# A change to a kernel

A Trainium2 kernel in Tile. Each change is traced through the code before it is run; then its result is given, and at the end why.

## The inputs

From the reference program:

~~~python
D_MODEL = 1024
BATCH = 1
SEQ = 256
DEPTH = 1
GRID_W = 64
CTX_LEN = 256
D_FOURIER = 512
F_GROUPS = 4
F_GROUP_DIM = D_FOURIER // F_GROUPS
D_RNN = 1024
RNN_HEADS = 8
RNN_BLOCK = D_RNN // RNN_HEADS
CONV_W = 4
CONV_LEFT = 2
LRU_C = 8.0
COL_R0 = D_FOURIER
COL_G0 = COL_R0 + D_RNN
COL_M0 = COL_G0 + D_RNN
D_IN = COL_M0 + 2 * D_MODEL
N_EXPERTS = 32
TOP_K = 4
D_EXPERT = 1024
SWIGLU_ALPHA = 1.702
SWIGLU_LIMIT = 7.0
MOE_BLOCK = 256
EPS = 1e-6
kernel_name = "hybrid_fnet_rglru_moe_dit_block"
_drawn_inputs = setup_inputs
def setup_inputs(seed: int = 0) -> dict:
    key = jax.random.key(seed)
    ks = jax.random.split(key, 32)
    f32 = jnp.float32
    nrm = lambda k, s, sc: jax.random.normal(k, s, f32) * sc
    u = jax.random.uniform(ks[16], (DEPTH, 2, D_RNN), f32, 0.9, 0.999)
    a0 = u ** (1.0 / LRU_C)
    lru_lambda = jnp.log(a0) - jnp.log1p(-a0)
    return {
        "x": nrm(ks[0], (BATCH, SEQ, D_MODEL), 1.0),
        "c": nrm(ks[1], (BATCH, D_MODEL), 1.0),
        "ctx": nrm(ks[2], (BATCH, CTX_LEN, D_MODEL), 1.0),
        "c_ctx": nrm(ks[3], (D_MODEL,), 1.0),
        "w_ada": nrm(ks[4], (DEPTH, D_MODEL, 6 * D_MODEL), 0.5 * D_MODEL ** -0.5),
        "b_ada": nrm(ks[5], (DEPTH, 6 * D_MODEL), 0.01),
        "norm1": 1.0 + nrm(ks[6], (DEPTH, D_MODEL), 0.02),
        "w_in": nrm(ks[7], (DEPTH, D_MODEL, D_IN), D_MODEL ** -0.5),
        "conv_w": nrm(ks[8], (DEPTH, CONV_W, D_RNN), CONV_W ** -0.5),
        "conv_b": nrm(ks[9], (DEPTH, D_RNN), 0.01),
        "gate_a_w": nrm(ks[10], (DEPTH, 2, RNN_HEADS, RNN_BLOCK, RNN_BLOCK), RNN_BLOCK ** -0.5),
        "gate_a_b": nrm(ks[11], (DEPTH, 2, D_RNN), 0.01),
        "gate_x_w": nrm(ks[12], (DEPTH, 2, RNN_HEADS, RNN_BLOCK, RNN_BLOCK), RNN_BLOCK ** -0.5),
        "gate_x_b": nrm(ks[13], (DEPTH, 2, D_RNN), 0.01),
        "lru_lambda": lru_lambda,
        "w_fourier": nrm(ks[14], (DEPTH, D_FOURIER, D_MODEL), D_FOURIER ** -0.5),
        "w_rnn": nrm(ks[15], (DEPTH, D_RNN, D_MODEL), D_RNN ** -0.5),
        "w_out": nrm(ks[17], (DEPTH, D_MODEL, D_MODEL), D_MODEL ** -0.5),
        "norm2": 1.0 + nrm(ks[18], (DEPTH, D_MODEL), 0.02),
        "w_router": nrm(ks[19], (DEPTH, D_MODEL, N_EXPERTS), D_MODEL ** -0.5),
        "b_router": nrm(ks[20], (DEPTH, N_EXPERTS), 0.01),
        "w_gu": nrm(ks[21], (DEPTH, N_EXPERTS, D_MODEL, 2 * D_EXPERT), D_MODEL ** -0.5),
        "b_gu": nrm(ks[22], (DEPTH, N_EXPERTS, 2 * D_EXPERT), 0.01),
        "w_down": nrm(ks[23], (DEPTH, N_EXPERTS, D_EXPERT, D_MODEL), D_EXPERT ** -0.5),
        "b_down": nrm(ks[24], (DEPTH, N_EXPERTS, D_MODEL), 0.01),
        "norm_f": 1.0 + nrm(ks[25], (D_MODEL,), 0.02),
    }
def setup_inputs(seed=0):
    import zlib
    import numpy as np
    out = dict(_drawn_inputs(seed))
    spreads = {}
    factors = {'norm1': 5.685,
     'conv_b': 3.313,
     'gate_a_b': 42.756,
     'gate_x_b': 33.135,
     'norm2': 13.02,
     'b_router': 31.158,
     'b_gu': 46.303,
     'b_down': 193.925,
     'norm_f': 22.294}
    for name, (base, spread) in spreads.items():
        noise = np.random.default_rng([zlib.crc32(name.encode()), seed]).standard_normal(out[name].shape)
        drawn = base * np.exp(spread * noise) if base else spread * noise
        out[name] = __import__('jax').numpy.asarray(drawn.astype(out[name].dtype))
    for name, factor in factors.items():
        out[name] = (out[name] * factor).astype(out[name].dtype)
    return out
~~~

## The kernel

This version passes the check below. Parts that the changes do not touch are left out, as marked.

~~~python
import math
from contextlib import ExitStack
import numpy as np
import concourse.bass as bass
import concourse.tile as tile
from concourse import mybir
from concourse._compat import with_exitstack
import concourse._compat as _compat
def _quiet(msg, *args, **kwargs):
    pass
_compat.warn_once_per_call_stack = _quiet
_compat.log.warn_once_per_call_stack = _quiet
F32 = mybir.dt.float32
F32R = mybir.dt.float32r
BF = mybir.dt.bfloat16
I32 = mybir.dt.int32
U32 = mybir.dt.uint32
AF = mybir.ActivationFunctionType
OP = mybir.AluOpType
AX = mybir.AxisListType
ET = mybir.EngineType
P = 128
T = 256
D = 1024
KD = D // P
DF = 512
NE = 32
TOPK = 4
FE = 1024
CAP = 64
SUB = 32
BOTH = 3 * SUB
EPS = 1e-6
ALPHA = 1.702
LIMIT = 7.0
SLOT = 2048
NSLOT = 19
NT2K = 8
CW = 256
LAST = NE
FIRST = 2
BIG = 3e38
LA = 4
WIDTH = 10
LAG = 0.0
ROOM = 3.59
SLACK = 1.55
SPARE = 0
ORDER = "a g0 a R1 a g1 four0 a a M0 four1 R2 g2 G3 G2 g3 a M4 G1 a R3 a g4 M1 g5 G0 M6 a M5 a f0 M2 a g6 g7 M7 M3 a f1 f2 r0 a f3 r1 a a r2 r3 o0 o1 a o2 o3"
KEEP = "179751691773701935118751"
BIAS = 8
HEAD = "ada0 R0 ada1 ada2 ada3 F0 ada4 F1 ada5 ada6 ada7"
STEPS = "p0 s0 l0 R0 p1 n0 s1 l1 p2 s2 l2 F0 p3 mR01 s3 mR02 l3 p4 mF02 F1 s4 mR03 mF03 l4 p5 mR04 s5 p6 mF14 l5 s6 p7 mF05 l6 mF15 s7 mR06 mF06 l7 mF07 mF17 mR07"
SPLIT = {"R0": "APVP", "F0": "VPVP", "F1": "APVP"}
WARM = 10
HEAD_END = 62.0
STEP = {"R": 5.85, "F": 2.95, "g": 2.85, "G": 2.95, "M": 2.95, "f": 2.95, "r": 2.95, "o": 2.95, "four": 2.0, "ada": 1.05}
def order_of(text):
    n = 0
    for w in text.split():
        if w == "a":
            yield "ada", n
            n += 1
        else:
            yield w.rstrip("0123456789"), int(w[-1])
S_C, S_CC, S_N1, S_N2, S_CW, S_CB, S_GA, S_GX, S_LAM, S_END = 0, 8, 16, 24, 32, 64, 72, 88, 104, 120
C_ID, C_UT, C_IO, C_END = 0, 128, 256, 512
B_CH, B_END = 512, 768
N_C = T // 2 + 1
@with_exitstack
def block_kernel(ctx: ExitStack, tc: tile.TileContext, x, cx, small, b_ada, w_ada0, w_ada, w_in, gate_w,
                 w_f, w_r, w_o, w_rt, b_rt, w_gu, b_gu, w_dn, b_dn, nf, c_a, c_b, out):
    nc = tc.nc
    V, S, G, PE = nc.vector, nc.scalar, nc.gpsimd, nc.tensor
    per = ctx.enter_context(tc.tile_pool(name="per", bufs=1))
    tmp = ctx.enter_context(tc.tile_pool(name="tmp", bufs=1))
    rng = ctx.enter_context(tc.tile_pool(name="rng", bufs=NSLOT))
    psp = ctx.enter_context(tc.tile_pool(name="psp", bufs=8, space=bass.MemoryType.PSUM))
    ctx.enter_context(tc.manual_schedule())
    def bank():
        return psp.tile([P, 512], F32, name="bank")
    def t2k(dt=F32):
        return tmp.tile([P, 512], dt, name="t2k", bufs=NT2K)
    def extra(name, shape=(P, 8 * 67)):
        return tmp.tile(list(shape), F32, name=name)
    def square_sum(src, acc):
        junk = tmp.tile([P, src.shape[-1]], BF, name="t2k", bufs=NT2K)
        S.activation(junk, src, AF.Square, accum_out=acc)
    now = [0.0]
    tf = {"A": 0.0, "V": 0.0, "P": 0.0, "D": 0.0}
    at = {}
    def book(e, cost, after=0.0):
        tf[e] = max(tf[e], now[0], after) + cost
        return tf[e]
    def least(after=0.0, **cost):
        return min(cost, key=lambda e: max(tf[e], now[0], after) + cost[e])
    free = [NSLOT]
    held = {}
    todo = []
    def slot(name, dt=F32):
        assert free[0] > 0, name
        free[0] -= 1
        t = rng.tile([P, SLOT], dt, name="slot")
        held[name] = t
        return t
    def drop(*names):
        for name in names:
            del held[name]
            free[0] += 1
    def load(name, src, a):
        t = slot(name)
        if a == 0:
            nc.sync.dma_start(out=t[:src.shape[0], :src.shape[1]], in_=src)
        else:
            nc.sync.dma_start(out=t.rearrange("p (a f) -> p a f", a=a) if a > 1 else t, in_=src)
        at[name] = book("D", 2.6, now[0] + 1.5) + 2.0
    def pump(keep=0):
        while todo and free[0] > keep:
            load(*todo.pop(0))
    def get(name, a):
        while name not in held:
            load(*todo.pop(0))
        return held[name].rearrange("p (a f) -> p a f", a=a)
# ... lines 124 to 155 left out
    sm = t2k()[:S_END, :P]
    nc.sync.dma_start(out=sm, in_=small)
    ca = per.tile([P, C_END], F32, name="ca")
    nc.sync.dma_start(out=ca, in_=c_a)
    ident = ca[:, C_ID:C_ID + P]
    before = ca[:, C_UT:C_UT + P]
    iota1 = ca[:, C_IO:C_IO + T]
    xs = per.tile([P, 2, D], F32, name="xs")
    hc = slot("hc").rearrange("p (t d) -> p t d", t=2)
    hx = slot("hx").rearrange("p (t d) -> p t d", t=2)
    for a, src in ((xs, x), (hc, cx)):
        for t in range(2):
            nc.sync.dma_start(out=a[:, t], in_=src[t * P:(t + 1) * P])
    b0 = t2k()[:2 * KD, :P]
    nc.sync.dma_start(out=b0, in_=b_ada[0:4].rearrange("a (b f) -> (a b) f", f=P))
    tf["D"] = 8.0
    pump(10)
    def ada_bias(g):
        b4 = t2k()[:4]
        nc.sync.dma_start(out=b4, in_=b_ada[4 * g:4 * g + 4])
        return b4
    def hilo(hi, lo, src, n, after=0.0):
        ca, cv = 0.2 + 0.00083 * n, 0.05 + 0.00074 * n
        if least(after, A=ca, V=cv) == "A":
# ... lines 180 to 185 left out
        if least(t, V=cv, P=cp + LAG) == "V":
# ... lines 187 to 190 left out
    def mm3(p, l, r, start, stop):
        PE.matmul(p, lhsT=l[0], rhs=r[0], start=start, stop=False, skip_group_check=True)
        PE.matmul(p, lhsT=l[0], rhs=r[1], start=False, stop=False, skip_group_check=True)
        PE.matmul(p, lhsT=l[1], rhs=r[0], start=False, stop=stop, skip_group_check=True)
    pt = bank()
    PE.transpose(pt[:, :S_END], sm, ident[:S_END, :S_END])
    smT = per.tile([P, S_END], F32, name="smT")
    V.tensor_copy(smT, pt[:, :S_END])
    sg = tmp.tile([P, 16], F32, name="sg")
    S.activation(sg, smT[:, S_C:S_C + 16], AF.Sigmoid)
    sil = tmp.tile([P, KD, 32], F32, name="ct")
# ... lines 202 to 204 left out
    def rstd_of(ss, n):
        v = tmp.tile([P, 4, 4], F32, name="rs", bufs=3)[:, :, :n]
        V.tensor_scalar(v[:, 0], ss, 0.25 / D, 0.25 * EPS, op0=OP.mult, op1=OP.add)
        S.activation(v[:, 1], v[:, 0], AF.Sqrt)
        V.reciprocal(v[:, 2], v[:, 1])
        for t in range(n):
            V.scalar_tensor_tensor(v[:, 3, t:t + 1], v[:, 2, t:t + 1], v[:, 0, t:t + 1], v[:, 1, t:t + 1],
                                   op0=OP.mult, op1=OP.add)
        V.reciprocal(v[:, 3], v[:, 3])
        return v[:, 3]
    lam = smT[:, S_LAM:S_END]
    sp = per.tile([P, 2, 16], F32, name="sp")
    lw = tmp.tile([P, 4, 16], F32, name="lw")
    def decay():
        G.tensor_scalar(lw[:, 0], lam, -1.0, None, op0=OP.mult)
        V.tensor_tensor(lw[:, 1], lam, lw[:, 0], op=OP.min)
        S.activation(lw[:, 1], lw[:, 1], AF.Exp)
        G.tensor_scalar(lw[:, 2], lw[:, 1], 2.0, None, op0=OP.add)
        V.reciprocal(lw[:, 2], lw[:, 2])
        G.tensor_mul(lw[:, 1], lw[:, 1], lw[:, 2])
        G.tensor_mul(lw[:, 2], lw[:, 1], lw[:, 1])
        G.tensor_scalar(lw[:, 3], lw[:, 2], 1.0 / 19, 1.0 / 17, op0=OP.mult, op1=OP.add)
        for j in (15, 13, 11, 9, 7, 5, 3, 1):
            G.tensor_mul(lw[:, 3], lw[:, 3], lw[:, 2])
            G.tensor_scalar(lw[:, 3], lw[:, 3], 1.0 / j, None, op0=OP.add)
        G.tensor_mul(lw[:, 3], lw[:, 3], lw[:, 1])
        G.tensor_scalar(lw[:, 3], lw[:, 3], 16.0, None, op0=OP.mult)
        G.tensor_scalar(lw[:, 0], lw[:, 0], 0.0, 8.0, op0=OP.max, op1=OP.mult)
        G.tensor_add(sp[:, 1], lw[:, 3], lw[:, 0])
        G.tensor_scalar(sp[:, 0], sp[:, 1], 0.5, None, op0=OP.mult)
        G.tensor_scalar(sp[:, 1], sp[:, 1], -1.0, None, op0=OP.mult)
    decay()
    ss = tmp.tile([P, 4], F32, name="ss", bufs=2)
    S.activation(sg[:, 0:1], sg[:, 0:1], AF.Sqrt)
    for i, src in enumerate((xs[:, 0], xs[:, 1], hc[:, 0], hc[:, 1])):
        if i % 2:
            V.scalar_tensor_tensor(hx[:, 1], src, 1.0, src, op0=OP.mult, op1=OP.mult, accum_out=ss[:, i:i + 1])
# ... lines 242 to 244 left out
    def normed(o):
        for t in range(2):
            S.activation(hx[:, t, o], xs[:, t, o], AF.Copy, scale=rs[:, t:t + 1])
        for t in range(2):
            V.tensor_scalar(hc[:, t, o], hc[:, t, o], rs[:, 2 + t:3 + t], None, op0=OP.mult)
    normed(slice(0, 2 * P))
    def ada_step(p, n, k):
        w = get(f"ada{n}", 4)
        for j in range(4):
            PE.matmul(p[32 * j:32 * j + 32], lhsT=sil[:, k, :], rhs=w[:, j], start=k == 0, stop=False,
                      skip_group_check=True)
        drop(f"ada{n}")
    def ada_end(p, b4, m):
        for j in range(4):
            PE.matmul(p[32 * j:32 * j + 32], lhsT=ident[0:4, j:j + 1].to_broadcast([4, 32]), rhs=b4,
                      start=False, stop=True, skip_group_check=True)
        S.activation(m, p, AF.Copy)
        return m
    def ada_cols(m):
        p = bank()
        for c in range(4):
            PE.transpose(p[:, c * P:(c + 1) * P], m[:, c * P:(c + 1) * P], ident)
        return p.rearrange("p (c v j r) -> p c v j r", c=4, v=2, j=2)
    def ada_row(m, j, dst, scale=1.0):
        p = bank()
        PE.matmul(p, lhsT=ident[:, 32 * j:32 * j + 1].to_broadcast([P, P]), rhs=m, start=True, stop=True)
        S.activation(dst, p, AF.Copy, scale=scale)
    sp_of, bk_of = {}, {}
    def split_half(it, j):
# ... lines 274 to 279 left out
        else:
            raw, key, last = get(f"{n}{c}", KD)[:, 4 * j:4 * j + 4], f"{n}{c}", j
        t = slot(f"{n}{c}s{j}", F32R).rearrange("p (s k f) -> p s k f", s=2, k=4)
        at[it, j] = hilo(t[:, 0], t[:, 1], raw, D, at.get(key, 0.0))
        if n == "f":
# ... lines 285 to 288 left out
    def hparts(k, i, o=0, n=T):
        return [h[:, k, o:o + n] for h in hT[i]]
    def pe_R(c, ks):
        if ks[0] == 0:
            bk_of["R", c] = [bank(), bank()]
        for k in ks:
            t = sp_of[("R", c), k // 4]
            for i in range(2):
                for a in range(2):
                    mm3(bk_of["R", c][i][:, a * T:(a + 1) * T], [t[:, s, k % 4, i * P:(i + 1) * P] for s in range(2)],
                        hparts(k, a), k == 0 and a == 0, k == KD - 1)
    def pe_w(it, j, acts):
        if j == 0:
            bk_of[it] = bank()
        t = sp_of[it, j]
        for k in range(4 * j, 4 * j + 4):
            for i in range(2):
                mm3(bk_of[it][:, i * T:(i + 1) * T], [t[:, s, k % 4, i * P:(i + 1) * P] for s in range(2)], acts(k),
                    k == 0 and i == 0, k == KD - 1)
    def pe_t(it, ks, acts):
        if ks[0] == 0:
            bk_of[it] = bank()
        for k in ks:
            t = sp_of[it, k // 4]
            for i in range(2):
                mm3(bk_of[it][:, i * T:(i + 1) * T], acts(k, i), [t[:, s, k % 4] for s in range(2)],
                    k == 0 and i == 0, k == KD - 1)
    def pe_f(it, j):
        if j == 0:
            bk_of[it] = bank()
        t = sp_of[it, 0]
        for g in range(4):
            mm3(bk_of[it][:, j * T:(j + 1) * T], [t[:, s, g, j * P:(j + 1) * P] for s in range(2)],
                [yTs[:, s, g] for s in range(2)], g == 0 and j == 0, g == 3)
    def two(p):
        return p.rearrange("p (a t) -> p a t", a=2)
    Z, U, A, L, GP, PG = {}, {}, {}, {}, {}, {}
    yl = None
    def tap(j, h):
        return smT[:, S_CW + j * KD + h:S_CW + j * KD + h + 1]
    def conv_z(c):
        ub = per.tile([P, 2, 512], F32, name="row")
        for i in range(2):
            h, p = 2 * c + i, bk_of["R", c][i]
            z = Z[h] = extra(f"b{h % 4}").rearrange("p (r l) -> p r l", r=8)
            U[h] = ub[:, i]
            S.activation(z[:, :, 2:66], p.rearrange("p (r l) -> p r l", r=8), AF.Copy)
# ... lines 336 to 342 left out
    def conv_u(h):
        e = V
        at["u", h] = book("V", 3.8, at["z", h])
        z, u = Z.pop(h), U[h]
        e.tensor_copy(z[:, 1:4, 0:2], z[:, 0:3, 64:66])
        e.tensor_copy(z[:, 0:3, 66:67], z[:, 1:4, 2:3])
        uu = u.rearrange("p (r l) -> p r l", r=8)
        e.tensor_scalar(uu, z[:, :, 0:64], tap(0, h), smT[:, S_CB + h:S_CB + h + 1], op0=OP.mult, op1=OP.add)
        for j in (1, 2, 3):
            e.scalar_tensor_tensor(uu, z[:, :, j:j + 64], tap(j, h), uu, op0=OP.mult, op1=OP.add)
    def gate_split(h):
        gw, us = [t2k(F32R), t2k(F32R)], [t2k(F32R), t2k(F32R)]
        key = f"gates{h // 4}"
        t = hilo(gw[0], gw[1], get(key, 4)[:, h % 4], 512, at[key])
        if h % 4 == 3:
            drop(key)
        at[("g", h), 0] = max(t, hilo(us[0], us[1], U[h], 512, at["u", h]))
        GP[h] = gw, us
    def pe_gates(h):
        gw, us = GP.pop(h)
        PG[h] = []
        for d in range(2):
            for i in range(2):
                p = bank()
                o = (2 * i + d) * P
                mm3(p, [g[:, o:o + P] for g in gw], us, True, True)
                PG[h].append(p)
    def lru_gates(h):
        if h % 2 == 0:
            L["a"] = slot(f"La{h}").rearrange("p (h d t) -> p h d t", h=2, d=2)
        A[h] = L["a"][:, h % 2]
        l = L[h] = slot(f"L{h}").rearrange("p (a d t) -> p a d t", a=2, d=2)
        for d in range(2):
            for i, s0 in ((0, S_GA), (1, S_GX)):
                c = s0 + d * KD + h
                S.activation(l[:, i, d], PG[h][2 * d + i], AF.Sigmoid, bias=smT[:, c:c + 1])
                t = book("A", 0.7 if d or i else 2.0)
            at["t", h] = book("P", 1.55, t)
            G.tensor_mul(l[:, 1, d], l[:, 1, d], U[h])
    def lru_decay(h):
        l = L[h]
        for d in range(2):
            c = d * KD + h
            S.activation(A[h][:, d], l[:, 0, d], AF.Exp, scale=sp[:, 1, c:c + 1])
            S.activation(l[:, 0, d], l[:, 0, d], AF.Tanh, scale=sp[:, 0, c:c + 1])
            at["d", h] = book("A", 1.45 if d or h % 2 else 2.7)
            V.scalar_tensor_tensor(l[:, 1, d], A[h][:, d], 1.0, l[:, 1, d], op0=OP.add, op1=OP.mult)
            at["b", h, d] = book("V", 1.06, at["d", h])
    def lru_sqrt(c):
        for h in (2 * c, 2 * c + 1):
            S.activation(L[h][:, 0], L[h][:, 0], AF.Sqrt)
            at["s", h] = book("A", 1.05 if h % 2 else 2.35)
    def lru_scan(h, d):
        l = L[h]
        V.tensor_mul(l[:, 0, d], l[:, 0, d], l[:, 1, d])
        a, b, y = A[h][:, d], l[:, 0, d], l[:, 1, d]
        if d == 0:
            V.tensor_tensor_scan(y, a, b, 0.0, op0=OP.mult, op1=OP.add)
        else:
            V.tensor_tensor_scan(y[:, T - 1::-1], a[:, T - 1::-1], b[:, T - 1::-1], 0.0, op0=OP.mult, op1=OP.add)
            V.tensor_tensor_scan(y[:, 2 * T - 1:T - 1:-1], a[:, 2 * T - 1:T - 1:-1], b[:, 2 * T - 1:T - 1:-1],
                                 y[:, 0:1], op0=OP.mult, op1=OP.add)
        at["sc", h, d] = book("V", 2.75 if d else 3.55, max(at["s", h], at["b", h, d]))
    def lru_out(h):
        nonlocal yl
        l = L[h]
        if yl is None:
            yl = slot("yl").rearrange("p (k t) -> p k t", k=KD)
        e, n, cost = (V, "V", 0.42) if least(V=0.42, P=1.1) == "V" else (G, "P", 1.1)
        at["y", h] = book(n, cost, at["sc", h, 1])
        e.tensor_add(yl[:, h], l[:, 1, 0, T:], l[:, 1, 1, T:])
        drop(f"L{h}")
        if h % 2:
            drop(f"La{h - 1}")
    az = []
    def fourier(i):
        nonlocal yTs
        if i == 0:
            for g in range(4):
# ... lines 422 to 432 left out
            return
        yTs = slot("yT", F32R).rearrange("p (s g t) -> p s g t", s=2, g=4)
        for g in range(4):
            if g % 2 == 0:
# ... lines 437 to 450 left out
        drop("ft")
    gl, yTs, ysp, ms = None, None, [], []
    mg, there = {}, set()
    def merge_slot(i):
        if i not in mg:
            mg[i] = slot(f"mg{i}").rearrange("p (k t) -> p k t", k=KD)
        return mg[i]
    n_gl = 0
    ft = zf = None
    units, pending = [], []
    def add(level, needs, engines, f, *args):
        units.append((level, len(at) + len(units), needs, engines, f, args))
        units.sort(key=lambda u: u[0])
    def slots_of(f):
        return 2 if f is ys_part and not ysp else 1 if f is lru_out and yl is None else 0
    def run_unit(force=False):
        for u in units:
            if all(k in at and (force or at[k] <= now[0] + SLACK) for k in u[2]) \
                    and (force or min(tf[e] for e in u[3]) < now[0] + ROOM and free[0] >= slots_of(u[4])):
                units.remove(u)
                u[4](*u[5])
                return True
        return False
    ada_p, ada_b = {}, {}
    g1b = None
    mod2 = per.tile([P, 2, KD], F32, name="mod2")
    wrt = tmp.tile([P, KD, NE], F32, name="gw")
    ss2 = tmp.tile([P, 2, 4], F32, name="ss2")
    pl = []
    def tokens(k, t):
        return hparts(k, 1, t * P, P)
    def x_half(k):
        return hparts(k, 1)
    def pre(it, j):
        n, c = it
        if n == "g":
            gate_split(c)
        elif n in w_of or n == "f":
            split_half(it, j)
    def mid(it, j):
# ... lines 491 to 497 left out
        elif n in "GM":
# ... lines 499 to 509 left out
        elif n == "ada":
# ... lines 511 to 515 left out
            if k == KD - 1:
                m = per.tile([P, 512], F32, name="m2") if g == 2 else t2k()
                ada_b[g] = ada_end(ada_p[g], ada_b[g], m)
                done_ada[g] = True
        if n == "f":
            if j:
                drop(f"f{c}s0")
        elif n in w_of:
            drop(f"{n}{c}s{j}")
    def ys_part(q):
        nonlocal ysp
        if not ysp:
            ysp = [slot(f"ys{s}", F32R).rearrange("p (k t) -> p k t", k=KD) for s in range(2)]
        o = slice(4 * q, 4 * q + 4)
        e, n, cost = (V, "V", 1.2) if least(V=1.2, P=2.3) == "V" else (G, "P", 2.3)
        e.tensor_mul(gl[:, o], gl[:, o], yl[:, o])
        at["ys", q] = hilo(ysp[0][:, o], ysp[1][:, o], gl[:, o], D, book(n, cost))
        if q:
            drop("gl", "yl")
    def post(it, j):
        nonlocal gl, ms, g1b, n_gl
        n, c = it
        banks[0] -= {"R": 2, "g": 4}.get(n, 1) * (j == 1 or n == "g") if n not in ("ada", "four") else n == "ada" and c % 8 == 7
# ... lines 539 to 545 left out
        elif n == "G" and j:
            if gl is None:
                gl = slot("gl").rearrange("p (k t) -> p k t", k=KD)
            V.tensor_copy(gl[:, 2 * c:2 * c + 2], two(bk_of[it]))
            book("V", 0.7)
# ... lines 551 to 592 left out
        elif n == "r" and j:
            if not ms:
                ms = [slot(f"ms{s}", F32R).rearrange("p (k t) -> p k t", k=KD) for s in range(2)]
            o = slice(2 * c, 2 * c + 2)
            V.scalar_tensor_tensor(mg[1][:, o], mg[1][:, o], 1.0, two(bk_of[it]), op0=OP.add, op1=OP.mult)
# ... lines 598 to 621 left out
    ones = per.tile([P, P], F32, name="ones")
    V.memset(ones, 1.0)
    lb = per.tile([P, NE], F32, name="lb")
    bt = per.tile([3 * NE, 2 * FE], BF, name="bt")
    sel = per.tile([3 * NE, NE], BF, name="sel")
    brt = per.tile([1, NE], F32, name="brt")
    iota0 = per.tile([P, NE], F32, name="iota0")
    V.tensor_scalar(iota0, iota1[:, :NE], -1.0, None, op0=OP.add)
    def bias_load():
        raw = slot("bias")
        at["bias"] = book("D", 2.5) + 2.0
        for g in range(3):
            nc.sync.dma_start(out=raw[g * NE:(g + 1) * NE], in_=b_gu)
        V.tensor_add(sel, ident[:3 * NE, :NE], ident[:3 * NE, NE:2 * NE])
        V.tensor_add(sel, sel, ident[:3 * NE, 2 * NE:3 * NE])
# ... lines 637 to 649 left out
    def router_tables():
        p = bank()
        for k in range(KD):
            PE.matmul(p[:, :NE], lhsT=mod2[:, 0, k:k + 1].to_broadcast([P, P]), rhs=wrt[:, k, :],
                      start=k == 0, stop=False)
        PE.matmul(p[:, :NE], lhsT=ones[0:1, :], rhs=brt, start=False, stop=True)
        V.tensor_copy(lb, p[:, :NE])
        V.tensor_mul(wrt, wrt, mod2[:, 1].unsqueeze(2).to_broadcast([P, KD, NE]))
    def residual(c, p):
        s = slice(c * CW, (c + 1) * CW)
        q = t2k()
        for t in range(2):
            V.tensor_mul(q[:, t * T:(t + 1) * T], p[:, t], g1b[c // 2][:, (c % 2) * CW:(c % 2 + 1) * CW])
            V.tensor_add(xs[:, t, s], xs[:, t, s], q[:, t * T:(t + 1) * T])
            square_sum(xs[:, t, s], ss2[:, t, c:c + 1])
    lq = {}
    def logits_t(c, engines="V"):
        q = lq[c] = t2k()
        n = 2 * T // len(engines)
        pT = [bank()[:, :n] for _ in engines]
        for i in range(4):
            t, o = i // 2, i * P
            PE.transpose(pT[o // n][:, o % n:o % n + P], xs[:, t, (2 * c + i % 2) * P:(2 * c + i % 2 + 1) * P], ident)
        for i, e in enumerate(engines):
            if e == "A":
                S.activation(q[:, i * n:(i + 1) * n], pT[i], AF.Copy)
            else:
                V.tensor_copy(q[:, i * n:(i + 1) * n], pT[i])
    def logits(c):
        if not pl:
            pl.extend([bank(), bank()])
        q = lq.pop(c)
        for t in range(2):
            for i in range(2):
                k = 2 * c + i
                PE.matmul(pl[t][:, :NE], lhsT=q[:, (2 * t + i) * P:(2 * t + i + 1) * P], rhs=wrt[:, k, :],
                          start=k == 0, stop=k == KD - 1)
    def small_tiles():
        return 4 * len(GP) + len(az) + 2 * (g1b is not None) + any(g not in (0, 2) and not done_ada[g] for g in ada_p)
    def may_pre(it):
        return it[0] != "g" or at.get(("u", it[1]), 1e9) <= now[0] + 1.0 and small_tiles() + 4 < NT2K
    done_ada = {1: False, 2: False}
    banks = [0]
    def banks_of(s):
        (n, c), j = s
        return {"R": 2, "g": 4, "four": 2}.get(n, 1) * (j == 0) if n != "ada" else (c % 8 == 0) + 2 * (c % 8 == 7)
# ... lines 696 to 709 left out
    sel2 = tmp.tile([P, 2], F32, name="sel2")
    V.tensor_reduce(sel2, ident.rearrange("p (j r) -> p r j", j=4)[:, :2], op=OP.add, axis=AX.X)
    mod = per.tile([P, 2, 2, KD], F32, name="mod")
    def warm(n):
        p = bank()
        for _ in range(n):
            PE.matmul(p[:, :P], lhsT=ident, rhs=ident, start=True, stop=True)
    bc = tmp.tile([P, 2 * KD], F32, name="bc")
    p = bank()
    PE.transpose(p[:, :2 * KD], b0, ident[:2 * KD, :2 * KD])
    V.tensor_copy(bc[:, :KD], p[:, :KD])
    V.tensor_scalar(bc[:, KD:], p[:, KD:2 * KD], 1.0, None, op0=OP.add)
    warm(WARM)
    def vectors(c):
# ... lines 724 to 735 left out
    def modulate(c):
        p, pk, m = hp[c]
        p = p[:, T:T + 4].rearrange("p (v r) -> p v r", v=2)
        for v in range(2):
            PE.matmul(p[:, v], lhsT=m[:, v * P:(v + 1) * P], rhs=sel2, start=True, stop=True)
        V.tensor_scalar(mod[:, :, 0, c], p[:, 0], bc[:, c:c + 1], None, op0=OP.add)
        V.tensor_scalar(mod[:, :, 1, c], p[:, 1], bc[:, KD + c:KD + c + 1], smT[:, S_N1 + c:S_N1 + c + 1],
                        op0=OP.add, op1=OP.mult)
# ... lines 744 to 749 left out
    def low(c):
        v = hp.pop(c)
        for a in range(2):
            V.tensor_sub(hT[a][1][:, c], v[:, a * T:(a + 1) * T], hT[a][0][:, c])
    hp = {}
    hT = []
    for j in range(2):
        hT.append([slot(f"hT{j}{s}", F32R).rearrange("p (k t) -> p k t", k=KD) for s in "hl"])
    heads = [(w[0], int(w[-1])) for w in SPLIT]
    n_of = dict.fromkeys(heads, 0)
    def head_mm(it, c):
        ks = range(n_of[it], c + 1)
        n_of[it] = c + 1
        if it[0] == "R":
            pe_R(it[1], ks)
        else:
            pe_t(it, ks, tokens)
    n_heads = len(heads)
    for w in STEPS.split():
# ... lines 769 to 780 left out
        else:
            raw = get(w, KD)
            for j in range(2):
                t = sp_of[(n, c), j] = slot(f"{w}s{j}", F32R).rearrange("p (s k f) -> p s k f", s=2, k=4)
                a, b = SPLIT[w][2 * j:2 * j + 2]
                if a == "A":
# ... lines 787 to 789 left out
                (V if b == "V" else G).tensor_sub(t[:, 1], raw[:, 4 * j:4 * j + 4], t[:, 0])
# ... lines 791 to 795 left out
    now[0] = HEAD_END
    ft = slot("ft")
    nc.sync.dma_start(out=ft[:, :B_END], in_=c_b)
    zf = ft[:, B_END:B_END + D].rearrange("p (t f) -> p t f", t=2)
    for it in heads:
# ... lines 801 to 803 left out
    banks[0] = 0
    nc.sync.dma_start(out=wrt, in_=w_rt.rearrange("(k p) e -> p k e", p=P))
    nc.sync.dma_start(out=brt, in_=b_rt)
    left = list(seq)
    made = set()
    def prepare(n, force=False):
        for s in left[:n]:
            if s not in made and (force or may_pre(s[0]) and free[0] > SPARE):
                assert s[0][0] != "g" or small_tiles() + 4 < NT2K, s
                pre(*s)
                made.add(s)
    def ripe(s):
        return (s in made or s[0][0] in ("four", "ada")) and all(at.get(k, 1e9) <= now[0] + SLACK for k in needs(*s))
# ... lines 817 to 858 left out
    g2b = per.tile([P, D], F32, name="row")
# ... lines 860 to 866 left out
    lg = per.tile([P, 2, NE + TOPK], F32, name="lg")
    G.memset(lg[:, :, NE:], -BIG)
    v8 = per.tile([P, 2, 8], F32, name="v8")
    mr = per.tile([P, 2, NE + TOPK], F32, name="mr")
    msk = per.tile([P, 2, NE], F32, name="msk")
    wts = per.tile([P, 2, NE], F32, name="wts")
    pos = per.tile([P, 2, NE], F32, name="pos")
    ex = per.tile([P, 2, 4], F32, name="ex")
    sq = tmp.tile([P, 2], F32, name="sq")
    V.tensor_reduce(sq, ss2, op=OP.add, axis=AX.X)
# ... lines 877 to 883 left out
        V.max(out=v8[:, t], in_=lg[:, t, :NE])
    V.memset(v8[:, :, TOPK:], -BIG)
    for t in range(2):
        V.match_replace(out=mr[:, t], in_to_replace=v8[:, t], in_values=lg[:, t], imm_value=BIG)
    V.tensor_scalar(msk, mr[:, :, :NE], BIG, None, op0=OP.is_equal)
    PE.matmul(p[:, :NE], lhsT=before, rhs=msk[:, 0], start=True, stop=True)
    PE.matmul(p[:, NE:2 * NE], lhsT=before, rhs=msk[:, 1], start=True, stop=False)
# ... lines 891 to 894 left out
    cnt = per.tile([1, NE], I32, name="cnt")
    def col(a, t, e):
        return a[:, t, e:e + 1] if e != "x" else cols[:, (2 if a is wts else 0) + t:(2 if a is wts else 0) + t + 1]
    def pick(parts):
        gm = tmp.tile([P, 2, 3 * CAP], F32, name="gm")[:, :, :sum(n for _, _, n in parts)]
        o = 0
        for e, s0, n in parts:
            for t in range(2):
                V.tensor_scalar(gm[:, t, o:o + n], iota1[:, s0:s0 + n], col(pos, t, e), rs2[:, t:t + 1],
                                op0=OP.is_equal, op1=OP.mult)
            o += n
        return gm
    def gather(gm, tiles):
        n = gm.shape[-1]
        w = min(n, P)
        m = 4 if n <= P else 2
        per_tile = 512 // w
        xT = [tiles[k // per_tile][:, k % per_tile * w:(k % per_tile + 1) * w] for k in range(KD)]
        xM = [tiles[-1][:, k * CAP:(k + 1) * CAP] for k in range(KD)]
        ps = [bank() for _ in range(KD // m)]
        for k in range(KD):
            p = ps[k // m][:, k % m * n:(k % m + 1) * n]
            for t in range(2):
                PE.matmul(p, lhsT=xs[:, t, k * P:(k + 1) * P], rhs=gm[:, t], start=t == 0, stop=t == 1)
        for k in range(KD):
            p = ps[k // m][:, k % m * n:(k % m + 1) * n]
            for o, c in ((xT[k], slice(0, w)), (xM[k], slice(w, n)))[:1 if n <= P else 2]:
                if k % 2:
                    S.activation(o, p[:, c], AF.Identity, bias=mod2[:, 0, k:k + 1], scale=mod2[:, 1, k:k + 1])
                else:
                    V.tensor_scalar(o, p[:, c], mod2[:, 1, k:k + 1], mod2[:, 0, k:k + 1], op0=OP.mult, op1=OP.add)
        return xT, xM
    def one_of(e):
        return sel[:, e:e + 1] if e != "x" else selx
    def gate_up(e, ps, xT, ks):
        for k in ks:
            wt = held[f"gu{e}.{k}"]
            for i, p in enumerate(ps):
                for j in range(2):
                    PE.matmul(p[j * CAP:(j + 1) * CAP], lhsT=xT[k],
                              rhs=wt[:, i * FE + j * 512:i * FE + (j + 1) * 512], start=k == 0, stop=False,
                              skip_group_check=True)
    def gate_bias(e, ps):
        for i, p in enumerate(ps):
            for j in range(2):
                PE.matmul(p[j * CAP:(j + 1) * CAP], lhsT=one_of(e).to_broadcast([3 * NE, CAP]),
                          rhs=bt[:, i * FE + j * 512:i * FE + (j + 1) * 512], start=False, stop=True,
                          skip_group_check=True)
    def up32(e, xT):
        p = bank()
        for k in range(KD):
            wt = held[f"gu{e}.{k}"]
            for j in range(4):
                PE.matmul(p[j * SUB:(j + 1) * SUB], lhsT=xT[k], rhs=wt[:, j * 512:(j + 1) * 512], start=k == 0,
                          stop=False, skip_group_check=True)
        for j in range(4):
            PE.matmul(p[j * SUB:(j + 1) * SUB], lhsT=one_of(e).to_broadcast([3 * NE, SUB]),
                      rhs=bt[:, j * 512:(j + 1) * 512], start=False, stop=True, skip_group_check=True)
        return [p[:CAP], p[CAP:]]
    def swiglu(ps, g, s, u):
        V.tensor_scalar(g, ps[0], LIMIT, None, op0=OP.min)
        S.activation(s, g, AF.Sigmoid, scale=ALPHA)
        V.tensor_scalar(u, ps[1], LIMIT, -LIMIT, op0=OP.min, op1=OP.max)
        V.scalar_tensor_tensor(g, u, 1.0, g, op0=OP.add, op1=OP.mult)
        V.tensor_mul(g, g, s)
        return g
    def act_t(g, aT, r=0):
        n = g.shape[0]
        p = bank()
        for c in range(4):
            PE.transpose(p[:, c * n:(c + 1) * n], g[:, c * P:(c + 1) * P], ident[r:r + n, r:r + n])
        V.tensor_copy(aT[:, :4 * n], p[:, :4 * n])
        return aT
    def down(e, aT, n):
        m = P // n
        w = D // m
        p = bank()
        for k in range(KD):
            wt = held[f"dn{e}.{k // 2}"]
            j, c = divmod(k, 4)
            o = (2 * c + j) * n
            for h in range(m):
                PE.matmul(p[h * n:(h + 1) * n, :w], lhsT=aT[:, o:o + n],
                          rhs=wt[:, (k % 2) * D + h * w:(k % 2) * D + (h + 1) * w],
                          start=k == 0, stop=k == KD - 1, skip_group_check=True)
        return p[:, :w]
    def spread(gw, e, s0, n):
        for t in range(2):
            V.tensor_scalar(gw[t], iota1[:, s0:s0 + n], col(pos, t, e), col(wts, t, e),
                            op0=OP.is_equal, op1=OP.mult)
    def comb(gw, ct):
        p = bank()
        for t in range(2):
            PE.transpose(p[:gw.shape[-1], t * P:(t + 1) * P], gw[:, t], ident)
        V.tensor_copy(ct, p[:gw.shape[-1], :T])
        return ct
    def rows_of(p, y, o):
        for j in range(4):
            V.tensor_mul(y[j // 2][o:o + SUB, j % 2 * 256:(j % 2 + 1) * 256], p[j * SUB:(j + 1) * SUB],
                         g2b[j * SUB:(j + 1) * SUB, j * 256:(j + 1) * 256])
    def block_x(s0, work):
        b = [extra(f"b{i}")[:, :512] for i in range(4)]
        x, _ = gather(pick([("x", s0, CAP)]), [b[0]])
        ps = [bank(), bank()]
        gate_up("x", ps, x, range(KD))
        gate_bias("x", ps)
        g = swiglu(ps, work[:, :512], b[2], b[3])
        gwx = tmp.tile([P, 2, P], F32, name="gwx")[:, :, :CAP]
        ct = tmp.tile([P, T], F32, name="ctx")[:CAP]
        spread([gwx[:, t] for t in range(2)], "x", s0, CAP)
        aT = act_t(g, b[0])
        comb(gwx, ct)
        p = down("x", aT, CAP)
        for j in range(2):
            V.tensor_mul(b[2 + j][:CAP], p[j * CAP:(j + 1) * CAP], g2b[j * CAP:(j + 1) * CAP, j * 512:(j + 1) * 512])
        for t in range(2):
            for h in range(2):
                PE.matmul(acc[t][h], lhsT=ct[:, t * P:(t + 1) * P], rhs=b[2 + h][:CAP], start=False, stop=False,
                          skip_group_check=True)
    gm = pick([(0, 0, CAP), (1, 0, CAP)])
    V.tensor_copy(cnt, pc[0:1, :NE])
    xT, xM = gather(gm, [t2k(), t2k()])
    for t in range(2):
        V.tensor_scalar(ex[:, t, 0:1], v8[:, t, 0:1], -1.0, None, op0=OP.mult)
        S.activation(wts[:, t], lg[:, t, :NE], AF.Exp, bias=ex[:, t, 0:1])
        V.scalar_tensor_tensor(wts[:, t], wts[:, t], 1.0, msk[:, t], op0=OP.mult, op1=OP.mult, accum_out=ex[:, t, 1:2])
        V.reciprocal(ex[:, t, 2:3], ex[:, t, 1:2])
        V.tensor_scalar(wts[:, t], wts[:, t], ex[:, t, 2:3], None, op0=OP.mult)
    acc = [[bank() for _ in range(2)] for _ in range(2)]
    def add_start(bd):
        wT = t2k()
        V.tensor_mul(bd, bd, g2b[:NE])
        p = bank()
        for t in range(2):
            PE.transpose(p[:NE, t * P:(t + 1) * P], wts[:, t], ident)
        V.tensor_copy(wT[:NE, :T], p[:NE, :T])
        for t in range(2):
            for j in range(2):
                s = slice(j * 512, (j + 1) * 512)
                PE.matmul(acc[t][j], lhsT=wT[:NE, t * P:(t + 1) * P], rhs=bd[:, s], start=False, stop=False,
                          skip_group_check=True)
                PE.matmul(acc[t][j], lhsT=ident, rhs=xs[:, t, s], start=False, stop=False, skip_group_check=True)
        drop("bd")
    _, counts = nc.values_load_multi_w_load_instructions(
        cnt, engines=[ET.PE, ET.Activation, ET.DVE],
        skip_runtime_bounds_check_because="a count of tokens, from 0 to 256 by construction")
    base = per.tile([P, NE], F32, name="base")
    posx = per.tile([P, 2, NE], F32, name="posx")
    more = per.tile([1, NE + 1], I32, name="more")
    lw2 = tmp.tile([NE, 4], F32, name="lw2")
    def leftover():
        p = bank()
        for t in range(2):
            PE.matmul(p[:NE, 0:1], lhsT=msk[:, t], rhs=ones[:, 0:1], start=t == 0, stop=t == 1)
        V.memset(base, float(BOTH))
        V.memset(base[:, :FIRST], float(CAP))
        PE.transpose(p[:NE, 1:2], base[0:1], ident[0:1, 0:1])
        V.tensor_copy(lw2[:, 3:4], p[:NE, 1:2])
        V.tensor_tensor(lw2[:, 0:1], p[:NE, 0:1], lw2[:, 3:4], op=OP.is_gt)
        for t in range(2):
            V.tensor_sub(posx[:, t], pos[:, t], base)
        p = bank()
        PE.matmul(p[:NE, 0:1], lhsT=before[:NE, :NE], rhs=lw2[:, 0:1], start=True, stop=True)
        PE.matmul(p[:NE, 1:2], lhsT=before[:NE, :NE], rhs=ones[:NE, 0:1], start=True, stop=True)
        V.tensor_copy(lw2[:, 1:3], p[:NE, 0:2])
        s2 = tmp.tile([NE, NE], F32, name="s2")
        V.tensor_scalar(s2, iota0[:NE], lw2[:, 1:2], lw2[:, 0:1], op0=OP.is_equal, op1=OP.mult)
        p = bank()
        PE.matmul(p[0:1, :NE], lhsT=lw2[:, 2:3], rhs=s2, start=True, stop=True)
        PE.matmul(p[0:1, NE:NE + 1], lhsT=lw2[:, 0:1], rhs=ones[:NE, 0:1], start=True, stop=True)
        V.tensor_copy(more, p[0:1, :NE + 1])
    cols = selx = nfb = n_more = None
    def last_slots():
        nonlocal cols, selx, nfb
        nfb = slot("nfb")[:, :D]
        nc.sync.dma_start(out=nfb, in_=bass.AP(tensor=nf.tensor, offset=nf.offset, ap=[[0, P], [1, D]]))
        with tc.If(n_more > 0):
            with tc.For_i(0, n_more) as i:
                e = nc.values_load(more[0:1, bass.ds(i, 1)], min_val=0, max_val=NE - 1,
                                   skip_runtime_bounds_check_because="the index of an expert by construction")
                for k in range(KD):
                    t = held[f"gux.{k}"] = rng.tile([P, SLOT], F32, name="slot")
                    nc.sync.dma_start(out=t, in_=w_gu[bass.ds(e * D + k * P, P), :])
                for k in range(KD // 2):
                    t = held[f"dnx.{k}"] = rng.tile([P, SLOT], F32, name="slot")
                    nc.sync.dma_start(out=t.rearrange("p (a f) -> p a f", a=2),
                                      in_=w_dn[bass.ds(e * FE + 2 * k * P, 2 * P), :].rearrange("(a p) f -> p a f", p=P))
                cols = tmp.tile([P, 4], F32, name="cols")
                for t in range(2):
                    V.tensor_copy(cols[:, t:t + 1], posx[:, t, bass.ds(e, 1)])
                    V.tensor_copy(cols[:, 2 + t:3 + t], wts[:, t, bass.ds(e, 1)])
                work = rng.tile([P, SLOT], F32, name="slot")
                selx = tmp.tile([3 * NE, 1], BF, name="selx")
                V.tensor_copy(selx, sel[:, bass.ds(e, 1)])
                for s0 in (0, CAP, 2 * CAP):
                    block_x(s0, work)
    def add_rows(ct, y, start=False, stop=False):
        for t in range(2):
            for j in range(2):
                PE.matmul(acc[t][j], lhsT=ct[:, t * P:(t + 1) * P], rhs=y[j], start=start, stop=stop,
                          skip_group_check=True)
    yx = [extra(n)[:, :512] for n in ("b2", "b3")]
    for y in yx:
        G.memset(y, 0.0)
    gwx = tmp.tile([P, 2, P], F32, name="gwx")
    G.memset(gwx, 0.0)
    def third_down(e, g):
        b = t2k()
        gw3, ct3 = b[:, :2 * CAP].rearrange("p (t c) -> p t c", t=2), b[:CAP, 256:]
        for t in range(2):
            V.tensor_scalar(gw3[:, t].rearrange("p (h c) -> p h c", h=2),
                            iota1[:, 2 * SUB:3 * SUB].unsqueeze(1).to_broadcast([P, 2, SUB]), col(pos, t, e),
                            col(wts, t, e), op0=OP.is_equal, op1=OP.mult)
        aT = act_t(g[CAP:], t2k(), CAP)
        comb(gw3, ct3)
        rs = [slice(j * SUB, (j + 1) * SUB) for j in range(2)]
        rows_of(down(e, aT, SUB), [g[r] for r in rs], 0)
        for t in range(2):
            for j in range(2):
                PE.matmul(acc[t][j], lhsT=ct3[rs[j], t * P:(t + 1) * P], rhs=g[rs[j]], start=False, stop=False,
                          skip_group_check=True)
    b1 = extra("b1")[:CAP, :512]
    G.memset(b1, 0.0)
    g_of, aT_of = {}, {}
    def loaded(name):
        pump()
        while name not in held:
            load(*todo.pop(0))
    def up(e):
        loaded(f"gu{e}.{KD - 1}")
        xs_of = [q[:, e % 2 * CAP:(e % 2 + 1) * CAP] for q in xT]
        g = g_of[e] = t2k()
        if e < FIRST:
            ps = [bank(), bank()]
            for k in range(KD):
                gate_up(e, ps, xs_of, [k])
                drop(f"gu{e}.{k}")
                pump()
            gate_bias(e, ps)
            swiglu(ps, g, t2k(), t2k())
            return
        swiglu(up32(e, [q[:, :SUB] for q in xs_of]), g[:CAP], t2k()[:CAP], t2k()[:CAP])
        with tc.If(counts[e] > SUB):
            swiglu(up32(e, [q[:, SUB:] for q in xs_of]), b1, t2k()[:CAP], t2k()[:CAP])
        with tc.If(counts[e] > 2 * SUB):
            swiglu(up32(e, [q[:, e % 2 * SUB:(e % 2 + 1) * SUB] for q in xM]), g[CAP:], t2k()[CAP:], t2k()[CAP:])
        for k in range(KD):
            drop(f"gu{e}.{k}")
        pump()
    def turn(e):
        p = bank()
        aT = aT_of[e] = t2k()
        if e < FIRST:
            parts = [(g_of[e], P)]
        else:
            parts = [(g_of[e][:CAP], CAP), (b1, CAP)]
        for i, (g, n) in enumerate(parts):
            for c in range(4):
                o = i * 256 + c * n
                PE.transpose(p[:, o:o + n], g[:, c * P:(c + 1) * P], ident[:n, :n])
        S.activation(aT, p, AF.Copy)
    up(0)
    turn(0)
    for e in range(LAST):
        i, final = (e - FIRST) % 4, e >= LAST - 2
        more_x = e % 2 == 0 and e + 2 < LAST
        if more_x:
            gm = pick([(e + 2, 0, CAP), (e + 3, 0, CAP), (e + 2, CAP, SUB), (e + 3, CAP, SUB)])
        if e < FIRST:
            if e == 0:
                gw = tmp.tile([P, 2, P], F32, name="gw")
            spread([gw[:, t, e * CAP:(e + 1) * CAP] for t in range(2)], e, 0, CAP)
        else:
            if i == 0:
                gw = tmp.tile([P, 2, P], F32, name="gw")
                if e > FIRST:
                    gwx = tmp.tile([P, 2, P], F32, name="gwx")
            spread([gw[:, t, i * SUB:(i + 1) * SUB] for t in range(2)], e, 0, SUB)
            if final:
                spread([gw[:, t, (i + 2) * SUB:(i + 3) * SUB] for t in range(2)], e, SUB, SUB)
            else:
                spread([gwx[:, t, i * SUB:(i + 1) * SUB] for t in range(2)], e, SUB, SUB)
        if e + 1 < LAST:
            up(e + 1)
        if more_x:
            xT, xM = gather(gm, [t2k(), t2k(), t2k()])
        loaded(f"dn{e}.{KD // 2 - 1}")
        aT = aT_of.pop(e)
        if e == 3:
            leftover()
        if e == 5:
            add_start(held["bd"][:NE, :D])
        if e == 6:
            n_more = nc.values_load(more[0:1, NE:NE + 1], min_val=0, max_val=NE,
                                    skip_runtime_bounds_check_because="a count of experts by construction")
        if e < FIRST:
            if e == 0:
                yp = [per.tile([P, 512], F32, name="m2"), extra("b0")[:, :512]]
            else:
                ct = comb(gw, tmp.tile([P, T], F32, name="ct"))
            p = down(e, aT, CAP)
            for j in range(2):
                r = slice(j * CAP, (j + 1) * CAP)
                V.tensor_mul(yp[j][e * CAP:(e + 1) * CAP], p[r], g2b[r, j * 512:(j + 1) * 512])
        else:
            if i == 0:
                add_rows(ct, yp, start=e == FIRST)
                if e > FIRST:
                    add_rows(ctx4, yx)
                yp = yx if final else [per.tile([P, 512], F32, name="m2"), extra("b0")[:, :512]]
            if i == 3 or e == LAST - 1:
                ct = comb(gw, tmp.tile([P, T], F32, name="ct"))
                if i == 3:
                    ctx4 = comb(gwx, tmp.tile([P, T], F32, name="ctx"))
            rows_of(down(e, aT, SUB), yp, i * SUB)
            with tc.If(counts[e] > SUB):
                rows_of(down(e, aT[:, 256:], SUB), yx, (i + 2 if final else i) * SUB)
            with tc.If(counts[e] > 2 * SUB):
                third_down(e, g_of[e])
        del g_of[e]
        for k in range(KD // 2):
            drop(f"dn{e}.{k}")
        if e + 1 < LAST:
            turn(e + 1)
    add_rows(ct, yx, stop=True)
    last_slots()
    ss3 = tmp.tile([P, 4], F32, name="ss", bufs=2)
    S.activation(ss2[:, 0, 0:1], ss2[:, 0, 0:1], AF.Sqrt)
    parts = [(t, j, slice(j * 512, (j + 1) * 512)) for t in range(2) for j in range(2)]
    for t, j, s in parts:
        square_sum(acc[t][j], ss3[:, 2 * t + j:2 * t + j + 1])
        if (t, j) != (1, 1):
            V.tensor_mul(xs[:, t, s], acc[t][j], nfb[:, s])
    s2 = tmp.tile([P, 2], F32, name="sq")
    V.tensor_reduce(s2, ss3.rearrange("p (t j) -> p t j", t=2), op=OP.add, axis=AX.X)
    rs3 = rstd_of(s2, 2)
    for t, j, s in parts:
        r = rs3[:, t:t + 1]
        if (t, j) == (1, 1):
            V.scalar_tensor_tensor(xs[:, t, s], acc[t][j], r, nfb[:, s], op0=OP.mult, op1=OP.mult)
        elif j == 0:
            S.activation(xs[:, t, s], xs[:, t, s], AF.Copy, scale=r)
        else:
            V.tensor_scalar(xs[:, t, s], xs[:, t, s], r, None, op0=OP.mult)
        nc.sync.dma_start(out=out[t * P:(t + 1) * P, s], in_=xs[:, t, s])
def _constants():
    ca = np.zeros((P, C_END), np.float32)
    ca[:, C_ID:C_ID + P] = np.eye(P)
    ca[:, C_UT:C_UT + P] = np.triu(np.ones((P, P)), 1)
    ca[:, C_IO:C_IO + T] = np.arange(1, T + 1)[None, :]
    l, k = np.meshgrid(np.arange(T), np.arange(T), indexing="ij")
    th = 2 * np.pi * ((l * k) % T) / T
    dft = np.concatenate([np.cos(th)[:, :N_C], np.sin(th)[:, 1:T // 2]], 1).reshape(2, P, T).transpose(1, 0, 2)
    l, k = np.meshgrid(np.arange(P), np.arange(P), indexing="ij")
    th = 2 * np.pi * ((l * k) % P) / P
    s = 1.0 / math.sqrt(T * P)
    cb = np.concatenate([dft.reshape(P, 2 * T), s * np.cos(th), -s * np.sin(th)], 1).astype(np.float32)
    return ca, cb
def _tiles(w, c):
    k, n = w.shape[0] // P, w.shape[1] // c
    return w.reshape(k, P, n, c).transpose(2, 1, 0, 3).reshape(n, P, k * c)
def _layout(inputs):
    a = {k: np.asarray(v) for k, v in inputs.items()}
    rows = [a[n].reshape(-1, P) for n in ("c", "c_ctx", "norm1", "norm2", "conv_w", "conv_b", "gate_a_b",
                                         "gate_x_b", "lru_lambda")]
    ca, cb = _constants()
    gates = np.stack([a[n].reshape(2, 2, 4, P, P) for n in ("gate_a_w", "gate_x_w")])
    r = {
        "x": a["x"].reshape(T, D),
        "ctx": a["ctx"].reshape(T, D),
        "small": np.concatenate(rows, 0),
        "b_ada": a["b_ada"].reshape(12, 512),
        "w_ada0": a["w_ada"].reshape(KD, P, 6, KD, P)[:, :, :2].transpose(3, 1, 0, 2, 4).reshape(KD, P, SLOT),
        "w_ada": a["w_ada"].reshape(KD, P, 3, SLOT)[:, :, 1:].transpose(2, 0, 1, 3),
        "w_in": _tiles(a["w_in"].reshape(D, -1), CW),
        "gate_w": gates.transpose(2, 4, 3, 0, 1, 5).reshape(2, P, SLOT),
        "w_fourier": _tiles(a["w_fourier"].reshape(DF, D), 512),
        "w_rnn": _tiles(a["w_rnn"].reshape(D, D), CW),
        "w_out": _tiles(a["w_out"].reshape(D, D), CW),
        "w_router": a["w_router"].reshape(D, NE),
        "b_router": a["b_router"].reshape(1, NE),
        "w_gu": a["w_gu"].reshape(NE * D, 2 * FE),
        "b_gu": a["b_gu"].reshape(NE, 2 * FE),
        "w_down": a["w_down"].reshape(NE * FE, D),
        "b_down": a["b_down"].reshape(NE, D),
        "norm_f": a["norm_f"].reshape(D),
        "const_a": ca,
        "const_b": cb,
    }
    return {k: np.ascontiguousarray(v) for k, v in r.items()}
def kernel(**inputs):
    import concourse.bacc as _bacc
    from concourse.bass_utils import run_bass_kernel_spmd as _run
    arrays = {f"in_{k}": v for k, v in _layout(inputs).items()}
    nc = _bacc.Bacc("TRN2", target_bir_lowering=False, num_devices=1)
    args = [nc.dram_tensor(k, v.shape, mybir.dt.from_np(v.dtype), kind="ExternalInput").ap()
            for k, v in arrays.items()]
    args.append(nc.dram_tensor("out_0", (T, D), F32, kind="ExternalOutput").ap())
    with tile.TileContext(nc) as tc:
        block_kernel(tc, *args)
    r = _run(nc, [arrays], core_ids=[0])
    return r.results[0]["out_0"].reshape(1, T, D)
~~~

## The check

Each version is built for the chip and then run in the instruction-level simulator with its race detector on. The run must end, and the outputs must be finite and agree with the reference within bounds. A version can fail by a data race, a semaphore race, a deadlock, NaN or inf, wrong values, a read of memory that it has not written, or a refusal by the build. The simulator fills memory that was never written with NaN and refuses most reads of bytes that still belong to an earlier tile. Tile gives a tile its slot at its first write; tiles of one tag take their slots in the order in which the code first writes them, while other ready work may be reordered; a deadlock over slots is found when the kernel is built. The race detector takes semaphore waits and drains, with what follows from them, as order. Queue order serves between TensorE's matmuls and transposes, except in the row-tile case below; on another engine it does not order a compute instruction's write after an earlier compute instruction's read, whatever the distance. It also counts as data races, when nothing orders them, two engines on one PSUM bank and 32-partition quadrant, reads included; two matmuls from different row tiles of one tiling mode into one bank and quadrant; and two Pool instructions in which different Q7 cores both read or both write the same 16 partitions, the cores being counted from each operand's start partition. A wait on an engine's compute instruction covers its earlier compute instructions. Most reads of SBUF or PSUM bytes last written under another tensor's name are refused, padding included.

## Change 1, to the kernel above

~~~diff
--- before.py
+++ after.py
@@ -1065,9 +1065,7 @@
         V.tensor_copy(more, p[0:1, :NE + 1])
     cols = selx = nfb = n_more = None
     def last_slots():
-        nonlocal cols, selx, nfb
-        nfb = slot("nfb")[:, :D]
-        nc.sync.dma_start(out=nfb, in_=bass.AP(tensor=nf.tensor, offset=nf.offset, ap=[[0, P], [1, D]]))
+        nonlocal cols, selx
         with tc.If(n_more > 0):
             with tc.For_i(0, n_more) as i:
                 e = nc.values_load(more[0:1, bass.ds(i, 1)], min_val=0, max_val=NE - 1,
@@ -1207,6 +1205,11 @@
                 if i == 3:
                     ctx4 = comb(gwx, tmp.tile([P, T], F32, name="ctx"))
             rows_of(down(e, aT, SUB), yp, i * SUB)
+            if e + 1 < LAST:
+                turn(e + 1)
+            else:
+                nfb = slot("nfb")[:, :D]
+                nc.sync.dma_start(out=nfb, in_=bass.AP(tensor=nf.tensor, offset=nf.offset, ap=[[0, P], [1, D]]))
             with tc.If(counts[e] > SUB):
                 rows_of(down(e, aT[:, 256:], SUB), yx, (i + 2 if final else i) * SUB)
             with tc.If(counts[e] > 2 * SUB):
@@ -1214,28 +1217,26 @@
         del g_of[e]
         for k in range(KD // 2):
             drop(f"dn{e}.{k}")
-        if e + 1 < LAST:
+        if e < FIRST:
             turn(e + 1)
+    last_slots()
     add_rows(ct, yx, stop=True)
-    last_slots()
     ss3 = tmp.tile([P, 4], F32, name="ss", bufs=2)
     S.activation(ss2[:, 0, 0:1], ss2[:, 0, 0:1], AF.Sqrt)
     parts = [(t, j, slice(j * 512, (j + 1) * 512)) for t in range(2) for j in range(2)]
     for t, j, s in parts:
         square_sum(acc[t][j], ss3[:, 2 * t + j:2 * t + j + 1])
-        if (t, j) != (1, 1):
+        if t == 0:
             V.tensor_mul(xs[:, t, s], acc[t][j], nfb[:, s])
     s2 = tmp.tile([P, 2], F32, name="sq")
     V.tensor_reduce(s2, ss3.rearrange("p (t j) -> p t j", t=2), op=OP.add, axis=AX.X)
     rs3 = rstd_of(s2, 2)
     for t, j, s in parts:
         r = rs3[:, t:t + 1]
-        if (t, j) == (1, 1):
+        if t:
             V.scalar_tensor_tensor(xs[:, t, s], acc[t][j], r, nfb[:, s], op0=OP.mult, op1=OP.mult)
-        elif j == 0:
+        else:
             S.activation(xs[:, t, s], xs[:, t, s], AF.Copy, scale=r)
-        else:
-            V.tensor_scalar(xs[:, t, s], xs[:, t, s], r, None, op0=OP.mult)
         nc.sync.dma_start(out=out[t * P:(t + 1) * P, s], in_=xs[:, t, s])
 def _constants():
     ca = np.zeros((P, C_END), np.float32)
~~~

### Trace

1. Diff, hunk by hunk.
   - `last_slots`: `nfb` leaves the nonlocal list. The `slot("nfb")` allocation (tag `slot`, pool `rng`) and its sync DMA leave the function.
   - Loop body, `e >= FIRST`: `turn(e + 1)` (one `t2k`, one PSUM bank) now stands before the two `tc.If(counts[e] ...)` blocks. At e=31, `nfb` is allocated and loaded there instead.
   - Loop tail: `turn(e + 1)` stays only for `e < FIRST`.
   - After the loop: `last_slots()` now stands before `add_rows(ct, yx, stop=True)`. Tags touched inside it: `slot`, `cols`, `selx`, `b0` to `b3`, `gm`, `gwx`, `ctx`, `bank`.
   - Tail: the `nfb` product on `xs` is made early only for t=0. For t=1 one `scalar_tensor_tensor` does everything.

2. Coverage of `turn`. `turn(0)` precedes the loop. e=0 gives `turn(1)` and e=1 gives `turn(2)`, both from the tail. e=2 gives `turn(3)` from the branch, e=15 gives `turn(16)`, e=30 gives `turn(31)`, and e=31 gives none. Each `aT_of.pop(e)` finds one entry. Inside `turn`, `aT` is a local name, so the outer `aT` used by `down(e, aT[:, 256:], SUB)` is still that of expert e.

3. Does the earlier `turn(e + 1)` read stale data? It reads `g_of[e + 1][:CAP]` and `b1`, which `up(e + 1)` writes (`b1` only inside its `tc.If(counts[e] > SUB)`), and `up(e + 1)` precedes `down(e, ...)` in the trip. The two If blocks of trip e write `yx`, `g_of[e]` and fresh `t2k` tiles, never `b1` or `g_of[e + 1]`. The values are the same at either place. `S.activation(aT, p, AF.Copy)` reads 512 columns of the bank, and the transposes fill 0 to 255 from `g` and 256 to 511 from `b1`, 64 columns each, all 128 partitions. Nothing unwritten is read.

4. Do the `t2k` slots (NT2K = 8) still suffice? Middle trip e=16, counted at `third_down(16)`:
   - `g_of[16]`: 1
   - `g_of[17]`: 1
   - the three tiles of `gather` for experts 18 and 19: 3
   - `aT_of[17]`, now already live: 1
   - `b` and the `act_t` target: 2

   That makes 8. The outer `aT` of expert 16 had its last read in the `counts[e] > SUB` block just before. During that earlier block the count is `g_of[16]`, `aT` 16, `g_of[17]`, three x tiles and `aT_of[17]`, which is 7. The peak in `up(e + 1)` is g, aT, three x tiles, new g and two swiglu temporaries, also 8, as earlier. For odd e the three x tiles persist and the count is the same. The last trips, e=30 and 31, have no new gather and need fewer. The tag holds, exactly full.

5. PSUM: `acc` keeps four of eight banks. The moved `turn` takes one bank, whose reader is the ScalarE copy directly after it. `down(e)` takes one, read by `rows_of`. At most a few of the four remaining banks are live, and none is held across by the moved lines.

6. `nfb` at e=31. `free[0]` at that point: `up(31)` has dropped all eight `gu31.*`, and only `dn31.0` to `dn31.3` are printed as still held, so the assertion in `slot` has room. The eight released `gu31` slots are last read by code before this point. Inside `last_slots` the loop takes 8 + 4 + 1 = 13 slots. With `nfb` that makes 14 of 19, and the `dn31` tiles have no later reader. The name `nfb` is assigned in the enclosing function and read there, so removing it from nonlocal is harmless.

7. Now the swap `last_slots()` before `add_rows(ct, yx, stop=True)`. Arithmetically, `block_x` adds to `acc` with `start=False, stop=False`, and sums commute, so the accumulated value would be the same. What about buffers that `add_rows` still needs? It reads `ct` (tag `ct`) and `yx`.
   - `ct`: `block_x` writes a tile named `ctx`, another tag. No clash.
   - `yx = [extra(n)[:, :512] for n in ("b2", "b3")]`: tags `b2` and `b3`.

   `extra` is `tmp.tile(list(shape), F32, name=name)` in a pool opened with `bufs=1`, so each of these tags has one slot.

8. Inside `last_slots`, `block_x` begins `b = [extra(f"b{i}")[:, :512] for i in range(4)]`. It asks for new tiles of tags `b0`, `b1`, `b2` and `b3`. The first write to the new `b2` is `swiglu(ps, work[:, :512], b[2], b[3])`: `S.activation(s, g, AF.Sigmoid, scale=ALPHA)` with s = `b[2]`. Then `V.tensor_scalar(u, ...)` writes `b[3]`. Could the old tiles already be free there?
   - Old `b0`: the last `yp` made from it is that of e=26. Trip e=30 sets `yp = yx`, and its `add_rows(ct, yp)` is the last reader of the old `b0`. It is free.
   - Old `b1`: last read in `turn(31)` at e=30. It is free.
   - Old `b2` and `b3`: `yx` is written by `rows_of` at e=30 and e=31 (the final trips) and read by `add_rows(ct, yx, stop=True)`, which now comes after the whole If. They are not free.

9. Following that to the end: the release of the old `b2` depends on all its accessors, the last of which are the matmuls with `rhs=y[0]` after `last_slots()`. The new `b2` cannot take its slot before that release. The If is emitted as one unit and `acc` is accumulated in it. Could the scheduler lift the final `add_rows` above the If? The kernel opens `tc.manual_schedule()`. The final `add_rows` also writes the `acc` banks that `block_x` writes, so in program order it follows the If's matmuls `PE.matmul(acc[t][h], ..., start=False, ...)`, and these depend on the new `b[2]` and `b[3]` through `rhs=b[2 + h][:CAP]`. The circle is: write of new `b2` → release of old `yx` → final `add_rows` → matmuls of `block_x` on `acc` → new `b2`. It closes.

10. Does it matter that `n_more` is usually 0? `with tc.If(n_more > 0)` depends on a runtime value, so its body is traced and given slots in every build. The cycle exists whatever the counts are.

11. Tail arithmetic, briefly. For t=0, `xs` becomes `acc * nfb`, then is scaled by `rs3` on ScalarE. For t=1, `xs` is `acc * r * nfb` on VectorE, with one PSUM input and one SBUF tensor, legal as in the (1, 1) case before. `square_sum` on ScalarE and `tensor_mul` on VectorE reading the same `acc` bank is an existing pair for t=0, and Tile serializes same-bank accesses of two engines. No fault here.

12. Weighing: the `t2k` count fits exactly, `nfb` and the tail close, and the moved `turn` reads right values. The swap leaves `yx` live across code that claims the only slots of tags `b2` and `b3`. That is certain on every schedule and is met while the kernel is being built, before any run. The forecast is a deadlock over slots found by the build.

Verdict before the run: it deadlocks (chance of passing: 4 in 100).

### Result

The version deadlocked.

~~~text
DeadlockException: Deadlock detected!
Tile b2_13511 (needed by I-13457, BassTileConditionalBlock from kernel.py::1069) is waiting for a slot of tag 'b2' (without tag= or offset=, a tile's tag is its name) of pool 'tmp' (bufs=1); all of that tag's slots are held by b2_3202.
If the tiles on a line above must be live at the same time, raise bufs= for their tag or give some of them another tag.
  line 1294, in kernel: with tile.TileContext(nc) as tc:
~~~

## Trying a fix

Steps 7 to 9 found this: `b2_3202` is the old `yx[0]`, kept live by the late `add_rows(ct, yx, stop=True)`, while `b2_13511` is the tile of `block_x` needed by I-13457, the `tc.If(n_more > 0)` at 1069. The tag has bufs=1.

~~~diff
--- before.py
+++ after.py
@@ -1220,6 +1220,6 @@
         if e < FIRST:
             turn(e + 1)
+    add_rows(ct, yx, stop=True)
     last_slots()
-    add_rows(ct, yx, stop=True)
     ss3 = tmp.tile([P, 4], F32, name="ss", bufs=2)
     S.activation(ss2[:, 0, 0:1], ss2[:, 0, 0:1], AF.Sqrt)
~~~

With `add_rows` first, every reader of the old `b2` and `b3` precedes the conditional, so both slots can be released to `block_x`. The early `nfb` load, the early `turn` and the new tail stay. The main risk is a second slot fault hidden by the first: `t2k` reaches exactly 8 of 8 in `third_down`, and 14 of 19 `slot` tiles are live in the expert loop. Both counts fit. Chance of passing: 92 in 100.

The patched version passed the check.

The pass fits the cause found, that with one slot per tag the old `yx` must be read for the last time before the conditional claims its tags; the patched version was not run on a chip. It cures the fault by taking back only the swap, and so gives up placing `last_slots()` before the final `add_rows`. The early `turn`, the early `nfb` load and the new tail passed with it. No count in the forecast was measured by itself. The 14 of 19 `slot` tiles are the count of step 6, for the `tc.For_i` inside `last_slots`; it is not a count for the loop over `e`, where `pump` loads further weights into the free slots.

## Why change 1 failed

The deciding rule is that a tag with `bufs=1` has one slot, kept until the last access to its tile, and that a tile first written inside a `tc.If` needs a slot in every build. It comes from the pool's opening line and the message. In the starting kernel `add_rows(ct, yx, stop=True)` stood before `last_slots()`, so the last reads of `yx` did not depend on the conditional block.

On a chip. The build stops while the instructions are being ordered, so no program exists and nothing reaches a chip.

The trace in hindsight. Step 8 decided it, by finding `yx` still to be read when `block_x` claims `b2` and `b3`. Step 9 closed the circle through `acc`, and the message confirms the `b2` part.

Step 4 is false in "The last trips, e=30 and 31, have no new gather and need fewer". In trip 30, `up(31)` still reads the three x tiles gathered in trip 28. With `g_of[30]`, `aT` 30, `g_of[31]` and two swiglu temporaries that makes 8, the same peak.

Step 10's "usually 0" is a guess. Step 6 rests partly on left-out lines for what else is held. The patched version keeps the early `turn` in the trips from 2 to 30, and it builds and passes, so the eight `t2k` slots suffice with it. That bears out the conclusion of step 4, though not each of its counts.

To carry over. When a block that allocates tiles is moved ahead of the last reader of older tiles, compare its tags and their `bufs` with the tiles that reader still needs, including tiles allocated only inside a runtime `tc.If`.
